# A change to a kernel

A Trainium2 kernel in Tile. Each change is traced through the code before it is run; then its result is given, and at the end why.

## The inputs

From the reference program:

~~~python
D_MODEL = 1024
BATCH = 1
SEQ = 1024
DEPTH = 1
GRID_W = 64
CTX_LEN = 256
N_HEADS = 8
QK_NOPE_DIM = 64
QK_ROPE_DIM = 32
V_HEAD_DIM = 64
QK_DIM = QK_NOPE_DIM + QK_ROPE_DIM
Q_LORA_RANK = 384
KV_LORA_RANK = 256
ROPE_BASE = 10000.0
Q_BLOCK = 128
LRU_WIDTH = 1280
LRU_BLOCKS = 10
LRU_BLOCK_W = LRU_WIDTH // LRU_BLOCKS
LRU_CONV_W = 4
LRU_C = 8.0
FFN_DIM = 2816
FFN_CONV_W = 3
EPS = 1e-6
OFF_KV = Q_LORA_RANK
OFF_KR = OFF_KV + KV_LORA_RANK
OFF_XB = OFF_KR + QK_ROPE_DIM
OFF_YB = OFF_XB + LRU_WIDTH
OFF_G = OFF_YB + LRU_WIDTH
IN_DIM = OFF_G + 2 * D_MODEL
kernel_name = "hybrid_mla_rglru_convffn_dit_block"
~~~

The reference program's inputs, by name, type and shape:

~~~text
x: float32 [1, 1024, 1024]
c: float32 [1, 1024]
ctx: float32 [1, 256, 1024]
c_ctx: float32 [1024]
w_mod: float32 [1, 1024, 6144]
b_mod: float32 [1, 6144]
norm1_g: float32 [1, 1024]
w_in: float32 [1, 1024, 5280]
b_gate: float32 [1, 2048]
q_norm_g: float32 [1, 384]
kv_norm_g: float32 [1, 256]
w_uq: float32 [1, 384, 768]
w_ukv: float32 [1, 256, 1024]
w_o_attn: float32 [1, 512, 1024]
lru_conv_w: float32 [1, 4, 1280]
lru_conv_b: float32 [1, 1280]
lru_w_a: float32 [1, 2, 10, 128, 128]
lru_b_a: float32 [1, 2, 1280]
lru_w_x: float32 [1, 2, 10, 128, 128]
lru_b_x: float32 [1, 2, 1280]
lru_lambda: float32 [1, 2, 1280]
w_o_lru: float32 [1, 1280, 1024]
w_out: float32 [1, 1024, 1024]
norm2_g: float32 [1, 1024]
w_up: float32 [1, 1024, 5632]
ffn_conv_w: float32 [1, 3, 2816]
ffn_conv_b: float32 [1, 2816]
w_down: float32 [1, 2816, 1024]
final_g: float32 [1024]
~~~

## The kernel

This version passes the check below. Parts that the changes do not touch are left out, as marked.

~~~python
from contextlib import ExitStack
import numpy as np
import concourse.bass as bass
import concourse.tile as tile
from concourse import bass_isa, mybir
from concourse.masks import make_identity
F32 = mybir.dt.float32
F32R = mybir.dt.float32r
AF = mybir.ActivationFunctionType
OP = mybir.AluOpType
PSUM = bass.MemoryType.PSUM
RED = bass_isa.ReduceOp
P = 128
D = 1024
T = 1024
C = 256
A = T + C
KT = D // P
H = 8
QK = 96
NOPE = 64
VD = 64
QL = 384
KVL = 256
W = 1280
NB = W // P
F = 2816
NF = F // P
GW = 64
EPS = 1e-6
SCALE = QK ** -0.5
SEGS = ((0, 512), (512, 512), (1024, 256))
M_KV, M_Q, M_XB, M_YB, M_GL = 0, 2, 5, 15, 25
_VECS = [
# ... lines 35 to 38 left out
_VOFF = {}
# ... lines 40 to 43 left out
NV = _n
class Block:
    def __init__(self, tc, a, out, dump=None, stop=99):
        self.tc, self.nc, self.a, self.out = tc, tc.nc, a, out
        self.dump = dump
        self.stop = stop
        self.uid = 0
    def name(self, s):
        self.uid += 1
        return f"{s}_{self.uid}"
    def split(self, src, hi, lo):
        self.nc.scalar.activation(hi, src, AF.Copy)
        self.nc.vector.tensor_tensor(lo, src, hi.bitcast(F32), op=OP.subtract)
    def fetch(self, src, n=D):
        raw = self.wp.tile([P, D], F32, tag="wraw", bufs=3, name=self.name("wraw"))
        self.nc.sync.dma_start(raw[:, :n], src)
        return raw
    def ahead(self, by=3000):
        return self.tc.high_priority(by)
    def load_w(self, src, n=D, raw=None):
        with self.ahead():
            return self._load_w(src, n, raw)
    def _load_w(self, src, n, raw):
        raw = self.fetch(src, n) if raw is None else raw
        hi = self.wp.tile([P, D], F32R, tag="whi", bufs=self.spare, name=self.name("whi"))
        lo = self.wp.tile([P, D], F32R, tag="wlo", bufs=self.spare, name=self.name("wlo"))
        self.split(raw[:, :n], hi[:, :n], lo[:, :n])
        return hi, lo
    def product(self, outs, wts, nk):
        nc = self.nc
        for k in range(nk):
            for j, (wp, rp) in enumerate(((0, 0), (0, 1), (1, 0))):
                for ps, rhs in outs:
                    nc.tensor.matmul(ps, wts(k, wp), rhs(k, rp),
                                     start=(k == 0 and j == 0), stop=(k == nk - 1 and j == 2))
    def vec(self, key, j=0):
        o, _ = _VOFF[key]
        return self.vecs[:, o + j:o + j + 1]
    def run(self):
        tc, nc, a = self.tc, self.nc, self.a
        dt = lambda s, n: tc.dram_tile(s, F32, name=n)
        self.qn_d = [dt([P, 2, T], f"qnd{j}") for j in range(4)]
        self.qr_d = [dt([P, 2, T], f"qrd{j}") for j in range(2)]
        self.k_d = [dt([P, 2, A], f"kd{j}") for j in range(4)]
        self.kr_d = dt([32, 2, A], "krd")
        self.v_d = [dt([P, 2, H, P], f"vd{b}") for b in range(A // P // 2)]
        self.lru_d = [dt([P, 2, T], f"lrud{n}") for n in range(NB)]
        self.gl_d = [dt([P, T], f"gld{n}") for n in range(16)]
        self.yb_d = [dt([P, T], f"ybd{n}") for n in range(KT)]
        self.x2_d = [dt([P, D], f"x2d{n}") for n in range(T // P)]
        self.sum_d = [dt([1, T], f"sumd{h}") for h in range(H - 1)]
        self.inv_d = [dt([1, T], f"invd{h}") for h in range(H - 1)]
        self.mod_d = [dt([1, D], f"modd{n}") for n in range(4)]
        self.ao_d = [dt([P, T], f"aod{n}") for n in range(4)]
        with ExitStack() as ctx:
            pool = lambda n, **k: tc.tile_pool(name=n, bufs=1, reuse_waits="tile", **k)
# ... lines 100 to 103 left out
            self.vecs = cp.tile([P, NV], F32, name="vecs")
            nc.sync.dma_start(self.vecs, a["vecs"])
            self.ident = cp.tile([P, P], F32, name="ident")
            make_identity(nc, self.ident)
            self.ones = cp.tile([P, 1], F32, name="ones")
            nc.vector.memset(self.ones, 1.0)
            self.eps = cp.tile([P, 1], F32, name="eps")
            nc.vector.memset(self.eps, EPS)
            with pool("h", side="right") as hp:
                self.big = lambda n, dt=F32R: hp.tile([P, T], dt, tag="big", bufs=2 * NB, name=n)
# ... lines 114 to 142 left out
    def hrhs(self, g):
        return lambda k, p: self.h[p][k][g]
    def start(self):
# ... lines 146 to 148 left out
        mod = cp.tile([P, 2, KT, 2], F32, name="mod1")
        amp = cp.tile([P, KT, 2], F32, name="amp1")
        cs = cp.tile([P, KT, 2], F32, name="cs")
# ... lines 152 to 155 left out
        with self.pool("st", side="right") as sp:
            wms, xs = [], []
            def mod_load(k):
                wms.append(sp.tile([P, KT, 2 * P], F32, tag="wm", bufs=4, name=f"wm{k}"))
                nc.sync.dma_start(wms[k], a["wmod1"][k])
            def row_load(t):
                xs.append(sp.tile([P, D], F32, tag="x", bufs=A // P, name=f"x{t}"))
                nc.sync.dma_start(xs[t], a["x"][t * P:(t + 1) * P, :] if t < T // P else a["ctx"][t * P - T:(t + 1) * P - T, :])
            def mod_chunk(k):
                zt = pp.tile([P, 3 * 512], F32, tag="z", bufs=2, name=f"modps{k}")
                ps, pt = zt[:2, :2 * P], zt[:, 512:516].rearrange("p (a b) -> p a b", a=2)
                for q in range(KT):
                    nc.tensor.matmul(ps, cs[:, q, :], wms[k][:, q, :], start=(q == 0), stop=(q == KT - 1))
                row = sp.tile([2, 2 * P], F32, tag="modrow", bufs=2, name=f"modrow{k}")
                nc.vector.tensor_copy(row, ps)
                for s in range(2):
                    nc.tensor.transpose(pt[:, s, :], row[:, s * P:(s + 1) * P], self.ident[:2, :2])
                nc.vector.tensor_scalar(mod[:, 0, k, :], pt[:, 0, :], self.vec("bsh1", k), None, op0=OP.add)
                nc.vector.tensor_scalar(mod[:, 1, k, :], pt[:, 1, :], self.vec("bsc1", k), 1.0, op0=OP.add, op1=OP.add)
                nc.vector.tensor_scalar(amp[:, k, :], mod[:, 1, k, :], self.vec("n1", k), None, op0=OP.mult)
            def rows(t):
                r = self.rowscale(sp, xs[t], self.stage("junk"))
                nc.vector.tensor_scalar(xs[t], xs[t], r, None, op0=OP.mult)
            def cols(g, k):
                c0, n = SEGS[g]
                j = 0 if g < 2 else 1
                ps = self.fp.tile([P, 512], F32, tag="f", bufs=2, name=f"tp{g}_{k}")
                for t in range(n // P):
                    nc.tensor.transpose(ps[:, t * P:(t + 1) * P], xs[c0 // P + t][:, k * P:(k + 1) * P], self.ident)
                self.modsplit(ps[:, :n], amp[:, k, j:j + 1], mod[:, 0, k, j:j + 1],
                              self.h[0][k][g], self.h[1][k][g], n)
# ... lines 187 to 200 left out
    def rowscale(self, pool, xt, junk):
        nc = self.nc
        ss = pool.tile([P, 1], F32, tag="ss", bufs=4, name=self.name("ss"))
        nc.scalar.activation(junk, xt, AF.Square, accum_out=ss)
        sd = pool.tile([P, 1], F32, tag="sd", bufs=4, name=self.name("sd"))
        nc.scalar.activation(sd, ss, AF.Sqrt, bias=self.eps, scale=1.0 / D)
        r = pool.tile([P, 1], F32, tag="rs", bufs=4, name=self.name("rs"))
        nc.vector.reciprocal(r, sd)
        return r
    def modsplit(self, ps, amp, sh, hi, lo, n):
        nc = self.nc
        tmp = self.stage("mtmp")
        nc.scalar.activation(tmp[:, :n], ps, AF.Identity, bias=sh, scale=amp)
        nc.vector.tensor_copy(hi, tmp[:, :n])
        nc.vector.tensor_tensor(lo, tmp[:, :n], hi.bitcast(F32), op=OP.subtract)
    def zproj(self, pp, m, nseg, raw=None):
        hi, lo = self.load_w(self.a["wz"][m], raw=raw)
        w = lambda k, p: (hi if p == 0 else lo)[:, k * P:(k + 1) * P]
        ps = pp.tile([P, 3 * 512], F32, tag="z", bufs=2, name=self.name("z"))
        outs = [(ps[:, c0:c0 + n], self.hrhs(g)) for g, (c0, n) in enumerate(SEGS[:nseg])]
        self.product(outs, w, KT)
        return ps
    def latent(self, sp, tag, j, nt, m, n, g_key, raw=None):
        nc = self.nc
        ps = self.zproj(self.pp, m + j, 3 if n == A else 2, raw)[:, :n]
        hi = sp.tile([P, n], F32R, tag=tag + "hi", bufs=nt, name=self.name(tag + "hi"))
        lo = sp.tile([P, n], F32R, tag=tag + "lo", bufs=nt, name=self.name(tag + "lo"))
        g = self.vec(g_key, j)
        nc.scalar.activation(hi, ps, AF.Copy, scale=g)
        nc.vector.scalar_tensor_tensor(lo, ps, g, hi.bitcast(F32), op0=OP.mult, op1=OP.subtract)
        s = sp.tile([P, A], F32, tag="sq", bufs=2, name=self.name("sq"))[:, :n]
        nc.scalar.activation(s, ps, AF.Square)
        return (hi, lo), s
    def norms(self, sp, sq, n, width):
        nc = self.nc
        m = n // P
        ps = self.fp.tile([P, 512], F32, tag="f", bufs=2, name=self.name("sums"))
        for j in range(m):
            nc.tensor.matmul(ps[:, j:j + 1], sq[:, j * P:(j + 1) * P], self.ones, start=True, stop=True)
        r = sp.tile([P, m], F32, name=self.name("r"))
        nc.scalar.activation(r, ps[:, :m], AF.Sqrt, bias=self.eps, scale=1.0 / width)
        nc.vector.reciprocal(r, r)
        ps = self.pp.tile([P, 3 * 512], F32, tag="z", bufs=2, name=self.name("norms"))
        for j in range(m):
            nc.tensor.matmul(ps[:, j * P:(j + 1) * P], r[:, j:j + 1].to_broadcast([P, P]), self.ident,
                             start=True, stop=True)
        rows = sp.tile([P, A], F32, tag="rb", bufs=1, name=self.name("rb"))[:, :n]
        nc.scalar.activation(rows, ps[:, :n], AF.Copy)
        return r, rows
    def latents(self):
        nc, a, pp = self.nc, self.a, self.pp
        half = A // 2
        with self.pool("lat") as sp:
            rings = ["stg"]
            def slot(i=[0]):
                i[0] += 1
                tag = rings[i[0] // 2 % len(rings)]
                return sp.tile([P, 2, half], F32R, tag=tag, bufs=2, name=self.name(tag))
            def store(src, dest, n, rows=P, by=None):
                for c0 in range(0, n, n // 2):
                    cut = slice(c0, c0 + n // 2)
                    x = src[:, cut]
                    if by is not None:
                        x = self.stage("nk")[:, :n // 2]
                        nc.vector.tensor_tensor(x, src[:, cut], by[:, cut], op=OP.mult)
                    st = slot()[:rows, :, :n // 2]
                    self.split(x, st[:, 0, :], st[:, 1, :])
                    nc.gpsimd.dma_start(dest[:, :, cut], st.bitcast(F32))
            kn, ks = zip(*[self.latent(sp, "k", j, 2, M_KV, A, "kvg", self.early[j]) for j in range(2)])
            nc.vector.tensor_tensor(ks[0], ks[0], ks[1], op=OP.add)
            cos = sp.tile([P, T], F32, name="cos")
            sin = sp.tile([P, T], F32, name="sin")
            nc.sync.dma_start(cos, a["cos"])
            nc.sync.dma_start(sin, a["sin"])
            rw = self.wp.tile([P, KT, 32], F32, tag="wraw", bufs=3, name="krraw")
            nc.sync.dma_start(rw, a["wkr"])
            rhl = self.wp.tile([P, KT, 96], F32R, tag="whi", bufs=self.spare, name="krw")
            nc.vector.memset(rhl[:, :, 64:96].bitcast(F32), 0.0)
            self.split(rw, rhl[:, :, 0:32], rhl[:, :, 32:64])
            ps = pp.tile([P, 3 * 512], F32, tag="z", bufs=2, name="krps")
            for k in range(KT):
                for p in range(2):
                    for g, (c0, n) in enumerate(SEGS):
                        nc.tensor.matmul(ps[:96, c0:c0 + n], rhl[:, k, :], self.hrhs(g)(k, p),
                                         start=(k == 0 and p == 0), stop=(k == KT - 1 and p == 1))
            kr = sp.tile([P, A], F32, tag="sq", bufs=2, name="kr")[:32]
            nc.scalar.activation(kr, ps[32:64, :A], AF.Copy)
            nc.vector.tensor_tensor(kr, kr, ps[0:32, :A], op=OP.add)
            self.rope(kr[:, :T], 32, cos, sin, self.stage("rot"))
            store(kr, self.kr_d, A, 32)
            kr_, kb = self.norms(sp, ks[0], A, KVL)
            uk = self.load_w(a["wuk"])
            qn, qs = [], None
            for j in range(4):
                if j < 3:
                    t, s = self.latent(sp, "q", j, 3, M_Q, T, "qg")
                    qn.append(t)
                    if qs is None:
                        qs = s
# ... lines 300 to 302 left out
                ps = pp.tile([P, 3 * 512], F32, tag="z", bufs=2, name=self.name("z"))
                outs = [(ps[:, c0:c0 + n], lambda k, p, c0=c0, n=n: kn[k][p][:, c0:c0 + n]) for c0, n in SEGS]
                self.product(outs, w, 2)
                store(ps[:, :A], self.k_d[j], A, by=kb)
            uv = self.load_w(a["wuv"])
            for b in range(A // P // 2):
                zp = pp.tile([P, 3 * 512], F32, tag="z", bufs=2, name=self.name("vps"))
                for t in range(2):
# ... lines 311 to 313 left out
                    self.product([(ps, lambda k, p: uv[p][:, k * 512:(k + 1) * 512])], sel, 2)
                    st = slot().rearrange("p a b -> p (a b)")[:, :H * P]
                    vt = st.rearrange("p (a e c) -> p a e c", a=4, e=2)
                    pv = ps.rearrange("p (a e c) -> p a e c", a=4, e=2)
                    r = kr_[:, i:i + 1]
                    for e in range(2):
                        hi = vt[:, :, e, 64 * e:64 * e + 64]
                        lo = vt[:, :, e, 64 - 64 * e:128 - 64 * e]
                        nc.scalar.activation(hi, pv[:, :, e, :], AF.Copy, scale=r)
                        nc.vector.scalar_tensor_tensor(lo, pv[:, :, e, :], r, hi.bitcast(F32), op0=OP.mult, op1=OP.subtract)
                    nc.gpsimd.dma_start(self.v_d[b][:, t], st.rearrange("p (a c) -> p a c", a=H).bitcast(F32))
                if b == 0:
                    _, qb = self.norms(sp, qs, T, QL)
                    rings.append("sq")
                if b % 2 == 0:
                    self.fill(b // 2 + 1)
            for i, j in enumerate((4, 0, 1, 5, 2, 3)):
# ... lines 331 to 333 left out
                ps = pp.tile([P, 3 * 512], F32, tag="z", bufs=2, name=self.name("z"))
                outs = [(ps[:, c0:c0 + n], lambda k, p, c0=c0, n=n: qn[k][p][:, c0:c0 + n]) for c0, n in SEGS[:2]]
                self.product(outs, w, 3)
                if j < 4:
                    store(ps[:, :T], self.qn_d[j], T, by=qb)
                else:
                    z = self.stage("zr")
                    nc.vector.tensor_tensor(z, ps[:, :T], qb, op=OP.mult)
                    self.rope(z, P, cos, sin, self.stage("rot"))
                    store(z, self.qr_d[j - 4], T)
    def rope(self, z, n, cos, sin, sw):
        nc = self.nc
        nc.vector.stream_shuffle(sw[:n], z, [(i + 16) % 32 for i in range(32)])
        nc.vector.tensor_tensor(sw[:n], sw[:n], sin[:n], op=OP.mult)
        nc.vector.tensor_tensor(z, z, cos[:n], op=OP.mult)
        nc.vector.tensor_tensor(z, z, sw[:n], op=OP.add)
    def lru(self):
# ... lines 351 to 355 left out
        e = cp.tile([P, n2], F32, name="sp_e")
        z = cp.tile([P, n2], F32, name="sp_z")
        z2 = cp.tile([P, n2], F32, name="sp_z2")
        sp4 = cp.tile([P, n2], F32, name="sp4")
        sp8 = cp.tile([P, n2], F32, name="sp8")
# ... lines 361 to 376 left out
        with self.pool("lru") as sp:
            late = self.late_mod(sp)
            T5 = lambda tag, n, dt=F32, bufs=1: sp.tile([P, A], dt, tag=tag, bufs=bufs, name=self.name(n))
            for b in range(NB):
                ps = self.zproj(pp, M_XB + b, 3)
                xc = T5("xc", "xc")
                cw = lambda k: self.vec("cw", 4 * b + k)
                for c0, n in ((0, T), (T, C)):
                    s, d = ps[:, c0:c0 + n], xc[:, c0:c0 + n]
                    nc.scalar.activation(d, s, AF.Identity, bias=self.vec("cb", b), scale=cw(2))
                    nc.vector.scalar_tensor_tensor(d[:, 2:], s[:, :n - 2], cw(0), d[:, 2:], op0=OP.mult, op1=OP.add)
# ... lines 388 to 392 left out
                gy = sp.tile([P, T], F32, tag="gy", bufs=1, name=self.name("gy"))
                nc.scalar.activation(gy, ps[:, :T], AF.Gelu_apprx_tanh)
                graw = sp.tile([P, 4, P], F32, tag="graw", bufs=1, name=self.name("graw"))
                nc.sync.dma_start(graw, a["wg"][b])
                ghi = sp.tile([P, 4, P], F32R, tag="ghi", bufs=1, name=self.name("ghi"))
                glo = sp.tile([P, 4, P], F32R, tag="glo", bufs=1, name=self.name("glo"))
                self.split(graw, ghi, glo)
                st = []
                for d in range(2):
                    res = []
                    for x in range(2):
                        pg = pp.tile([P, 3 * 512], F32, tag="z", bufs=2, name=self.name("g"))
                        outs = [(pg[:, c0:c0 + n], lambda k, p, c0=c0, n=n: (xh if p == 0 else xl)[:, c0:c0 + n])
                                for c0, n in SEGS]
                        self.product(outs, lambda k, p: (ghi if p == 0 else glo)[:, 2 * d + x, :], 1)
                        t = T5(("ta", "tb")[x], "gate", bufs=2)
                        nc.scalar.activation(t, pg[:, :A], AF.Sigmoid, bias=self.vec(("ba", "bx")[x], 2 * b + d))
                        res.append(t)
                    nc.vector.tensor_tensor(res[1], res[1], xc, op=OP.mult)
                    st.append(res)
                    next(late, None)
                for d in range(2):
                    r = st[d][0]
                    s = T5("tc", "s", bufs=2)
                    i = 2 * b + d
# ... lines 418 to 420 left out
                    nc.vector.tensor_scalar(r, s, -1.0, 1.0, op0=OP.mult, op1=OP.add)
                    nc.vector.scalar_tensor_tensor(s, s, 2.0, s, op0=OP.subtract, op1=OP.mult)
                    st[d].append(s)
                for d in range(2):
                    av, u, s = st[d]
                    nc.scalar.activation(s, s, AF.Sqrt, scale=-1.0)
                    nc.vector.tensor_tensor(u, u, s, op=OP.mult)
# ... lines 428 to 433 left out
                    next(late, None)
                hf, hb = st[0][2], st[1][2]
                nc.vector.tensor_tensor(hf[:, :T], hf[:, :T], hb[:, :T], op=OP.add)
                nc.vector.tensor_tensor(gy, gy, hf[:, :T], op=OP.mult)
                so = sp.tile([P, 2, T], F32R, tag="lo", bufs=1, name=self.name("lruo"))
                self.split(gy, so[:, 0, :], so[:, 1, :])
                nc.gpsimd.dma_start(self.lru_d[b], so.bitcast(F32))
                self.fill(3 + (b + 1) * 9 // NB if b < NB - 1 else 16)
            for _ in late:
                pass
    def attention(self):
        tc, nc, a = self.tc, self.nc, self.a
        sp, pp = self.ap, self.app
        QC = 256
        NT = A // P
        N = H * (T // QC)
        B5 = range(NT // 2)
        neg = sp.tile([P, P], F32R, name="neg")
        nc.vector.memset(neg.bitcast(F32), -1.0 / 64)
        oacc = pp.tile([P, 2, QC], F32, name="oacc")
        kv = {}
        class Rows:
            pass
        def heads(h):
            kts, vts = [], []
            for b in B5:
                kt = sp.tile([QK, 2, 2 * P], F32R, tag="k", bufs=10, name=f"k{h}_{b}")
                cols = slice(2 * P * b, 2 * P * (b + 1))
                nc.sync.dma_start(kt[:NOPE].bitcast(F32), self.k_d[h // 2][NOPE * (h % 2):NOPE * (h % 2 + 1), :, cols])
                nc.sync.dma_start(kt[NOPE:].bitcast(F32), self.kr_d[:, :, cols])
                kts.append(kt)
            for b in B5:
                vt = sp.tile([P, 2, P], F32R, tag="v", bufs=10, name=f"v{h}_{b}")
                nc.sync.dma_start(vt.bitcast(F32), self.v_d[b][:, :, h, :])
                vts.append(vt)
            kv[h] = kts, vts
        def rows(i):
            r = Rows()
            r.i, r.h, r.c = i, i // (T // QC), i % (T // QC)
            r.e = r.h % 2
            if r.c == 0:
                heads(r.h)
            r.k, r.v = kv[r.h]
            r.q = sp.tile([QK, 2, QC], F32R, tag="q", bufs=3, name=f"q{i}")
            cols = slice(r.c * QC, (r.c + 1) * QC)
            nc.sync.dma_start(r.q[:NOPE].bitcast(F32), self.qn_d[r.h // 2][NOPE * r.e:NOPE * (r.e + 1), :, cols])
            nc.sync.dma_start(r.q[NOPE:].bitcast(F32), self.qr_d[r.h // 4][32 * (r.h % 4):32 * (r.h % 4 + 1), :, cols])
            r.mx = sp.tile([P, 2, QC], F32, tag="mx", bufs=1, name=f"mx{i}")
            r.s, r.p, r.ph, r.pl = [], [], [], []
            return r
        def score(r, b):
            s = pp.tile([P, 2, QC], F32, tag="s", bufs=5, name=f"s{r.i}_{b}")
            for j in range(2):
                for i, (kp, qp) in enumerate(((0, 0), (0, 1), (1, 0))):
                    nc.tensor.matmul(s[:, j, :], r.k[b][:, kp, j * P:(j + 1) * P], r.q[:, qp, :],
                                     start=(j == 0 and i == 0), stop=False, skip_group_check=True)
            r.s.append(s)
        def peak(r, b):
            if b == 0:
                nc.scalar.activation(r.mx, r.s[0], AF.Copy)
            else:
                nc.vector.tensor_tensor(r.mx, r.s[b], r.mx, op=OP.max)
        def peak_all(r):
            r.m = sp.tile([P, QC], F32, tag="m", bufs=2, name=f"m{r.i}")
            nc.vector.tensor_tensor(r.m, r.mx[:, 0, :], r.mx[:, 1, :], op=OP.max)
            nc.gpsimd.partition_all_reduce(r.m, r.m, P, RED.max)
        def peak_parts(r):
            r.mf = sp.tile([P, QC], F32R, tag="mf", bufs=2, name=f"mf{r.i}")
            nc.vector.tensor_copy(r.mf, r.m)
            nc.vector.tensor_tensor(r.mf[64:], r.m[64:], r.mf[64:].bitcast(F32), op=OP.subtract)
        def less_peak(r, b):
            nc.tensor.matmul(r.s[b], neg, r.mf.unsqueeze(1).to_broadcast([P, 2, QC]), start=False, stop=True,
                             skip_group_check=True)
        def weight(r, b):
            p = sp.tile([P, 2, QC], F32, tag="p", bufs=5, name=f"p{r.i}_{b}")
            nc.scalar.activation(p, r.s[b], AF.Exp, scale=SCALE)
            r.p.append(p)
        def upper(r, b):
            t = sp.tile([P, 2, QC], F32R, tag="ph", bufs=5, name=f"ph{r.i}_{b}")
            nc.scalar.activation(t, r.p[b], AF.Copy)
            r.ph.append(t)
        def lower(r, b):
            t = sp.tile([P, 2, QC], F32R, tag="pl", bufs=5, name=f"pl{r.i}_{b}")
            nc.vector.tensor_tensor(t, r.p[b], r.ph[b].bitcast(F32), op=OP.subtract)
            r.pl.append(t)
        def add_a(r):
            r.acc = sp.tile([P, 2, QC], F32, tag="acc", bufs=1, name=f"acc{r.i}")
            nc.vector.tensor_tensor(r.acc, r.p[0], r.p[1], op=OP.add)
        def add_b(r):
            r.acb = sp.tile([P, 2, QC], F32, tag="acb", bufs=1, name=f"acb{r.i}")
            nc.gpsimd.tensor_tensor(r.acb, r.p[2], r.p[3], op=OP.add)
            nc.gpsimd.tensor_tensor(r.acb, r.acb, r.p[4], op=OP.add)
        def add_all(r):
            nc.vector.tensor_tensor(r.acc, r.acc, r.acb, op=OP.add)
            r.sm = sp.tile([P, QC], F32, tag="sm", bufs=2, name=f"sm{r.i}")
            nc.vector.tensor_tensor(r.sm, r.acc[:, 0, :], r.acc[:, 1, :], op=OP.add)
            nc.gpsimd.partition_all_reduce(r.sm, r.sm, P, RED.add)
            if r.h < H - 1:
                nc.sync.dma_start(self.sum_d[r.h][:, r.c * QC:(r.c + 1) * QC], r.sm[0:1])
        def value(r, b):
            r.o = oacc[:, r.i % 2, :]
            for j in range(2):
                for i, pt in enumerate((r.ph, r.pl)):
                    nc.tensor.matmul(r.o, r.v[b][:, j, :], pt[b][:, j, :],
                                     start=(b == 0 and j == 0 and i == 0), stop=(b == NT // 2 - 1 and j == 1 and i == 1),
                                     skip_group_check=True)
        def out_a(r):
            r.own, oth = slice(64 * r.e, 64 * r.e + 64), slice(64 - 64 * r.e, 128 - 64 * r.e)
            r.ao = sp.tile([P, QC], F32, tag="ao", bufs=2, name=f"ao{r.i}")
            nc.scalar.activation(r.ao[r.own], r.o[oth], AF.Copy)
        def out_b(r):
            o = r.ao[r.own]
            nc.vector.tensor_tensor(o, r.o[r.own], o, op=OP.add)
            if r.h < H - 1:
                nc.sync.dma_start(self.ao_d[r.h // 2][r.own, r.c * QC:(r.c + 1) * QC], o)
        def divide(r):
            cols = slice(r.c * QC, (r.c + 1) * QC)
            o = r.ao[r.own]
            nc.vector.reciprocal(r.sm[r.own], r.sm[r.own])
            if r.i < N - 1:
                nc.vector.tensor_tensor(o, o, r.sm[r.own], op=OP.mult)
                nc.gpsimd.dma_start(self.ao_d[r.h // 2][r.own, cols], o)
            else:
                nc.vector.tensor_tensor(raw[r.h // 2][r.own, cols], o, r.sm[r.own], op=OP.mult)
        def invert(r):
            if r.h < H - 1 and r.c == T // QC - 1:
                spread = lambda d: d.rearrange("o (p q) -> (o p) q", p=P)
                rs = sp.tile([P, T // P], F32, tag="rs", bufs=2, name=f"rs{r.h}")
                nc.sync.dma_start(rs, spread(self.sum_d[r.h]))
                nc.vector.reciprocal(rs, rs)
                nc.sync.dma_start(spread(self.inv_d[r.h]), rs)
        raw, inv = [], []
        def outputs_load():
            for j in range(4):
                raw.append(self.big(f"raw{j}", F32))
                inv.append(self.big(f"inv{j}", F32))
            for j in range(4):
                if j < 3:
                    nc.sync.dma_start(raw[j], self.ao_d[j])
                else:
                    nc.sync.dma_start(raw[j][:VD], self.ao_d[j][:VD])
                for e in range(2 if j < 3 else 1):
                    nc.sync.dma_start(inv[j][VD * e:VD * (e + 1)], self.inv_d[2 * j + e].to_broadcast([VD, T]))
            self.at = [(self.big(f"ah{j}"), self.big(f"al{j}")) for j in range(4)]
        def outputs(j):
            n = P if j < 3 else VD
            nc.vector.tensor_tensor(raw[j][:n], raw[j][:n], inv[j][:n], op=OP.mult)
        FIRST, LAST = 1, N - 0.5
        upto = lambda x: min(max(0, int(KT * 60 * (x - FIRST) / (LAST - FIRST))), KT * 60)
        lt, raws, parts, hold = self.lt, {}, {}, {}
        def project_f(m, j):
            if m < KT:
                raws[m, j] = self.fetch(a["wol"][m][:, 5 * P * j:5 * P * (j + 1)], 5 * P)
        def project_w(m, j):
            parts[m, j] = self._load_w(None, 5 * P, raws.pop((m, j)))
            project_f(m + 1, j)
        def project(u):
            m, v, q = u // 60, u // 15 % 4, u % 15
            j, g = v // 2, (v in (1, 2)) ^ (m % 2)
            if u % 60 == 0:
                hold["gb"] = self.stage("gb")
                nc.sync.dma_start(hold["gb"], self.gl_d[KT + m])
                hold["st"] = self.stage("yb")
            if j == 0 and q == 0:
                hold[g] = self.fp.tile([P, 512], F32, tag="f", bufs=2, name=f"f{u}")
            f = hold[g]
            hi, lo = parts[m, j]
            k, (wp, rp) = q // 3, ((0, 0), (0, 1), (1, 0))[q % 3]
            nc.tensor.matmul(f, (hi, lo)[wp][:, k * P:(k + 1) * P], lt[5 * j + k][rp][:, g * 512:(g + 1) * 512],
                             start=(j == 0 and q == 0), stop=(j == 1 and q == 14))
            if q < 14:
                return
            if j == 1:
                cut = slice(g * 512, (g + 1) * 512)
                d, gb = hold["st"][:, cut], hold["gb"][:, cut]
                after.append(lambda: nc.scalar.activation(d, f, AF.Copy))
                after.append(lambda: nc.gpsimd.tensor_tensor(d, d, gb, op=OP.mult))
            if v == 3:
                st = hold["st"]
                after.append(lambda: nc.gpsimd.dma_start(self.yb_d[m], st))
            if v % 2 == 1 and m + 1 < KT:
                after.append(lambda: project_w(m + 1, j))
        after = []
        share = lambda x, y: [project(u) for u in range(upto(x), upto(y))]
        with tc.manual_schedule(engines={mybir.EngineType.PE, mybir.EngineType.Activation, mybir.EngineType.DVE,
                                         mybir.EngineType.Pool}):
            cur = rows(0)
            def recurrence(lo, hi):
                for n in range(lo, hi):
                    for p in range(2):
                        t = self.lt[n][p] = self.big(f"l{n}_{p}")
                        tc.keep_in_program_order(nc.sync.dma_start(t.bitcast(F32), self.lru_d[n][:, p, :]))
            recurrence(0, 2)
            for b in B5:
                score(cur, b)
                peak(cur, b)
            project_f(0, 0)
            project_f(0, 1)
            project_w(0, 0)
            peak_all(cur)
            project_w(0, 1)
            peak_parts(cur)
            old = None
            waiting = []
            for i in range(N):
                new = rows(i + 1) if i + 1 < N else None
                if i < 3:
                    recurrence((2, 5, 8)[i], (5, 8, NB)[i])
                for b in B5:
                    less_peak(cur, b)
                if old is not None:
                    add_all(old)
                    out_b(old)
                    waiting.append(old)
                for b in (0, 1, 2):
                    weight(cur, b)
                if new is not None:
                    score(new, 0)
                    peak(new, 0)
                for b in (3, 4):
                    weight(cur, b)
                if new is not None:
                    for b in B5[1:]:
                        score(new, b)
                        peak(new, b)
                add_b(cur)
                if new is not None:
                    peak_all(new)
                for b in B5:
                    upper(cur, b)
                    lower(cur, b)
                while after:
                    after.pop(0)()
                share(i, i + 1)
                for b in B5:
                    value(cur, b)
                if new is not None:
                    peak_parts(new)
                if i == N - 1:
                    outputs(2)
                    outputs(3)
                add_a(cur)
                out_a(cur)
                if old is not None and old.h == H - 1:
                    divide(old)
                if len(waiting) > 1:
                    invert(waiting.pop(0))
                old, cur = cur, new
                if i == N - 3:
                    outputs_load()
                if i == N - 2:
                    outputs(0)
                    outputs(1)
            while after:
                after.pop(0)()
            add_all(old)
            nc.gpsimd.dma_start(raw[3][VD:, :T - QC], self.ao_d[3][VD:, :T - QC])
            out_b(old)
            for j in range(3):
                self.split(raw[j], *self.at[j])
            divide(old)
            self.split(raw[3], *self.at[3])
    def stage(self, n):
        return self.wp.tile([P, T], F32, tag="st", bufs=2, name=self.name(n))
    def fill(self, upto):
        nc = self.nc
        for m in range(self.gl_next, upto):
            hi, lo = self.load_w(self.a["wz"][M_GL + m])
            st = self.stage("gst")
            for g in range(2):
                ps = self.fp.tile([P, 512], F32, tag="f", bufs=2, name=self.name("f"))
                self.product([(ps, self.hrhs(g))], lambda k, p: (hi if p == 0 else lo)[:, k * P:(k + 1) * P], KT)
                nc.scalar.activation(st[:, g * 512:(g + 1) * 512], ps, AF.Sigmoid,
                                     bias=self.vec("bga" if m < 8 else "bgb", m % 8))
            nc.gpsimd.dma_start(self.gl_d[m], st)
        self.gl_next = max(upto, self.gl_next)
    def late_mod(self, sp):
        nc, a, tc = self.nc, self.a, self.tc
        for v in range(4):
            acc = sp.tile([P, D], F32, tag="macc", bufs=2, name=f"macc{v}")
            for k in range(KT):
                w = sp.tile([P, D], F32, tag="mw", bufs=2, name=f"mw{v}_{k}")
                nc.gpsimd.dma_start(w, a["wmod2"][v, k])
                if k == 0:
                    i = nc.vector.tensor_scalar(acc, w, self.cs[:, 0, 0:1], None, op0=OP.mult)
# ... lines 719 to 721 left out
                yield
            nc.gpsimd.partition_all_reduce(acc, acc, P, RED.add)
            bm = sp.tile([P, D], F32, tag="mw", bufs=2, name=f"bm{v}")[:1]
            nc.gpsimd.dma_start(bm, a["rows"][v:v + 1])
            nc.gpsimd.tensor_tensor(acc[:1], acc[:1], bm, op=OP.add)
            nc.gpsimd.dma_start(self.mod_d[v], acc[:1])
    def merge(self):
        tc, nc, a = self.tc, self.nc, self.a
        pp = self.dpp
        m2 = lambda dt, n: self.mp.tile([P, KT, 512], dt, tag="m2", bufs=4, name=n)
        self.g1r, self.g2r = (self.mp.tile([P, D], F32, name=f"g{v}r") for v in range(2))
        with self.pool("mrg", side="right") as sp:
            ld = lambda n: sp.tile([P, D], F32, tag="ld", bufs=4, name=n)
            at = self.at
            first = self.fetch(a["woa"][0], 4 * P)
            self.stage("place")
            nc.gpsimd.dma_start(self.g1r, self.mod_d[0].to_broadcast([P, D]))
            nc.gpsimd.dma_start(self.g2r, self.mod_d[3].to_broadcast([P, D]))
            self.late = self.mp.tile([P, 2 * KT], F32, name="mod2")
            for v in (1, 2):
                nc.gpsimd.dma_start(self.late[:, (v - 1) * KT:v * KT], self.mod_d[v].rearrange("o (k p) -> p (o k)", p=P))
            mg = [m2(F32, f"mg{g}") for g in range(2)]
            for m in range(KT):
                hi, lo = self.load_w(a["woa"][m], 4 * P, None if m else first)
                ps = pp.tile([P, T], F32, tag="z", bufs=3, name=f"ya{m}")
                outs = [(ps[:, c0:c0 + n], lambda k, p, c0=c0, n=n: at[k][p][:, c0:c0 + n]) for c0, n in SEGS[:2]]
                self.product(outs, lambda k, p: (hi if p == 0 else lo)[:, k * P:(k + 1) * P], 4)
                ga, yb = ld(f"ga{m}"), ld(f"yb{m}")
                nc.sync.dma_start(ga, self.gl_d[m])
                nc.sync.dma_start(yb, self.yb_d[m])
                nc.vector.tensor_tensor(ga, ga, ps, op=OP.mult)
                for g in range(2):
                    c = slice(g * 512, (g + 1) * 512)
                    nc.vector.tensor_tensor(mg[g][:, m, :], ga[:, c], yb[:, c], op=OP.add)
            wt = []
            for k in range(KT):
                raw = self.fetch(a["wout"][k])
                ts = (self.big(f"woh{k}"), self.big(f"wol{k}"))
                self.split(raw, *ts)
                wt.append(ts)
            o = _VOFF["n2"][0]
            amp = self.cp.tile([P, KT], F32, name="amp2")
            nc.vector.scalar_tensor_tensor(amp, self.late[:, KT:], 1.0, self.vecs[:, o:o + KT], op0=OP.add, op1=OP.mult)
            self.h2 = []
            for g in range(2):
                xs = []
                for t4 in range(4):
                    t = 4 * g + t4
                    ms = [self.wp.tile([P, KT, P], F32R, tag=("whi", "wlo")[p], bufs=self.spare, name=f"ms{p}_{t}") for p in range(2)]
# ... lines 771 to 774 left out
                    ps = pp.tile([P, D], F32, tag="z", bufs=3, name=f"yo{t}")
# ... lines 776 to 785 left out
                for k in range(KT):
                    ps = self.fp.tile([P, 512], F32, tag="f", bufs=2, name=f"tq{g}_{k}")
# ... lines 788 to 791 left out
    def ffn(self):
# ... lines 793 to 795 left out
        with self.pool("ffn", side="right") as sp:
            x2 = []
            for t in range(nt):
                xt = sp.tile([P, D], F32, name=f"x2_{t}")
# ... lines 800 to 804 left out
            def up(j, apart=False):
                hi, lo = self.load_w(a["wup"][j])
                ps = pp.tile([P, T], F32, tag="z", bufs=3, name=self.name("up"))
                outs = [(ps[:, c0:c0 + n], r) for c0, n, r in rhs]
                for o in [[x] for x in outs] if apart else [outs]:
                    self.product(o, lambda k, p: (hi if p == 0 else lo)[:, k * P:(k + 1) * P], KT)
                return ps
            G = 2
            for f0 in range(0, NF, G):
                acts, wds = [], []
                for f in range(f0, f0 + G):
# ... lines 816 to 824 left out
                    act = sp.tile([P, 2, T], F32R, tag="act", bufs=4, name=f"act{f}")
# ... lines 826 to 829 left out
                    wd = sp.tile([P, 2, D], F32R, tag="wd", bufs=4, name=f"wd{f}")
                    self.split(raw, wd[:, 0, :], wd[:, 1, :])
                    wds.append(wd)
                for t in range(nt):
                    for c0 in (0, 512):
                        ps = self.fp.tile([P, 512], F32, tag="f", bufs=2, name=self.name("dn"))
# ... lines 836 to 844 left out
def layout(i):
    f = np.ascontiguousarray
    def tiles(w):
        k, m = w.shape
        return f(w.reshape(k // P, P, m // P, P).transpose(2, 1, 0, 3))
    def col(v):
        return v.reshape(-1, P).T
# ... lines 852 to 878 left out
    def perdir(v):
        return v.reshape(2, NB, P).transpose(2, 1, 0).reshape(P, 2 * NB)
# ... lines 881 to 892 left out
    cid = np.tile(np.arange(GW), T // GW).astype(np.float32)
# ... lines 894 to 896 left out
    a["cos"] = f(np.tile(np.concatenate([cos, cos]), (4, 1)).astype(np.float32))
    a["sin"] = f(np.tile(np.concatenate([-sin, sin]), (4, 1)).astype(np.float32))
    return a
def kernel(**inputs):
    import concourse.bacc as bacc
    from concourse.bass_utils import run_bass_kernel_spmd
    arrays = layout({k: np.asarray(v) for k, v in inputs.items()})
    nc = bacc.Bacc("TRN2", target_bir_lowering=False, num_devices=1)
    aps = {k: nc.dram_tensor(f"in_{k}_dram", v.shape, F32, kind="ExternalInput").ap() for k, v in arrays.items()}
    out = nc.dram_tensor("out_0_dram", (T, D), F32, kind="ExternalOutput").ap()
    with tile.TileContext(nc) as tc:
        Block(tc, aps, out).run()
    r = run_bass_kernel_spmd(nc, [{f"in_{k}_dram": v for k, v in arrays.items()}], core_ids=[0])
    return r.results[0]["out_0_dram"].reshape(1, T, D)
~~~

## The check

Each version is built for the chip and then run in the instruction-level simulator with its race detector on. The run must end, and the outputs must be finite and agree with the reference within bounds. A version can fail by a data race, a semaphore race, a deadlock, NaN or inf, wrong values, a read of memory that it has not written, or a refusal by the build. The simulator fills memory that was never written with NaN and refuses most reads of bytes that still belong to an earlier tile. Tile gives a tile its slot at its first write; tiles of one tag take their slots in the order in which the code first writes them, while other ready work may be reordered; a deadlock over slots is found when the kernel is built. The race detector takes semaphore waits and drains, with what follows from them, as order. Queue order serves between TensorE's matmuls and transposes, except in the row-tile case below; on another engine it does not order a compute instruction's write after an earlier compute instruction's read, whatever the distance. It also counts as data races, when nothing orders them, two engines on one PSUM bank and 32-partition quadrant, reads included; two matmuls from different row tiles of one tiling mode into one bank and quadrant; and two Pool instructions in which different Q7 cores both read or both write the same 16 partitions, the cores being counted from each operand's start partition. A wait on an engine's compute instruction covers its earlier compute instructions. Most reads of SBUF or PSUM bytes last written under another tensor's name are refused, padding included.

## Change 1, to the kernel above

~~~diff
--- before.py
+++ after.py
@@ -85,7 +85,7 @@
         self.qn_d = [dt([P, 2, T], f"qnd{j}") for j in range(4)]
         self.qr_d = [dt([P, 2, T], f"qrd{j}") for j in range(2)]
         self.k_d = [dt([P, 2, A], f"kd{j}") for j in range(4)]
-        self.kr_d = dt([32, 2, A], "krd")
+        self.kr_d = dt([33, 2, A], "krd")
         self.v_d = [dt([P, 2, H, P], f"vd{b}") for b in range(A // P // 2)]
         self.lru_d = [dt([P, 2, T], f"lrud{n}") for n in range(NB)]
         self.gl_d = [dt([P, T], f"gld{n}") for n in range(16)]
@@ -287,7 +287,11 @@
             nc.scalar.activation(kr, ps[32:64, :A], AF.Copy)
             nc.vector.tensor_tensor(kr, kr, ps[0:32, :A], op=OP.add)
             self.rope(kr[:, :T], 32, cos, sin, self.stage("rot"))
-            store(kr, self.kr_d, A, 32)
+            store(kr, self.kr_d[:32], A, 32)
+            st = slot()[:1]
+            nc.vector.memset(st.bitcast(F32), -1.0)
+            for c0 in (0, half):
+                nc.gpsimd.dma_start(self.kr_d[32:, :, c0:c0 + half], st.bitcast(F32))
             kr_, kb = self.norms(sp, ks[0], A, KVL)
             uk = self.load_w(a["wuk"])
             qn, qs = [], None
@@ -448,8 +452,6 @@
         NT = A // P
         N = H * (T // QC)
         B5 = range(NT // 2)
-        neg = sp.tile([P, P], F32R, name="neg")
-        nc.vector.memset(neg.bitcast(F32), -1.0 / 64)
         oacc = pp.tile([P, 2, QC], F32, name="oacc")
         kv = {}
         class Rows:
@@ -457,7 +459,7 @@
         def heads(h):
             kts, vts = [], []
             for b in B5:
-                kt = sp.tile([QK, 2, 2 * P], F32R, tag="k", bufs=10, name=f"k{h}_{b}")
+                kt = sp.tile([QK + 1, 2, 2 * P], F32R, tag="k", bufs=10, name=f"k{h}_{b}")
                 cols = slice(2 * P * b, 2 * P * (b + 1))
                 nc.sync.dma_start(kt[:NOPE].bitcast(F32), self.k_d[h // 2][NOPE * (h % 2):NOPE * (h % 2 + 1), :, cols])
                 nc.sync.dma_start(kt[NOPE:].bitcast(F32), self.kr_d[:, :, cols])
@@ -471,22 +473,22 @@
             r = Rows()
             r.i, r.h, r.c = i, i // (T // QC), i % (T // QC)
             r.e = r.h % 2
-            if r.c == 0:
-                heads(r.h)
+            if i == 0 or r.c == 2 and r.h < H - 1:
+                heads(r.h + (i > 0))
             r.k, r.v = kv[r.h]
-            r.q = sp.tile([QK, 2, QC], F32R, tag="q", bufs=3, name=f"q{i}")
+            r.q = sp.tile([QK + 1, 2, QC], F32R, tag="q", bufs=3, name=f"q{i}")
             cols = slice(r.c * QC, (r.c + 1) * QC)
             nc.sync.dma_start(r.q[:NOPE].bitcast(F32), self.qn_d[r.h // 2][NOPE * r.e:NOPE * (r.e + 1), :, cols])
-            nc.sync.dma_start(r.q[NOPE:].bitcast(F32), self.qr_d[r.h // 4][32 * (r.h % 4):32 * (r.h % 4 + 1), :, cols])
+            nc.sync.dma_start(r.q[NOPE:QK].bitcast(F32), self.qr_d[r.h // 4][32 * (r.h % 4):32 * (r.h % 4 + 1), :, cols])
             r.mx = sp.tile([P, 2, QC], F32, tag="mx", bufs=1, name=f"mx{i}")
             r.s, r.p, r.ph, r.pl = [], [], [], []
             return r
         def score(r, b):
             s = pp.tile([P, 2, QC], F32, tag="s", bufs=5, name=f"s{r.i}_{b}")
             for j in range(2):
-                for i, (kp, qp) in enumerate(((0, 0), (0, 1), (1, 0))):
-                    nc.tensor.matmul(s[:, j, :], r.k[b][:, kp, j * P:(j + 1) * P], r.q[:, qp, :],
-                                     start=(j == 0 and i == 0), stop=False, skip_group_check=True)
+                for qp in range(2):
+                    nc.tensor.matmul(s[:, j, :], r.k[b][:QK, 0, j * P:(j + 1) * P], r.q[:QK, qp, :],
+                                     start=(j == 0 and qp == 0), stop=False, skip_group_check=True)
             r.s.append(s)
         def peak(r, b):
             if b == 0:
@@ -497,13 +499,12 @@
             r.m = sp.tile([P, QC], F32, tag="m", bufs=2, name=f"m{r.i}")
             nc.vector.tensor_tensor(r.m, r.mx[:, 0, :], r.mx[:, 1, :], op=OP.max)
             nc.gpsimd.partition_all_reduce(r.m, r.m, P, RED.max)
-        def peak_parts(r):
-            r.mf = sp.tile([P, QC], F32R, tag="mf", bufs=2, name=f"mf{r.i}")
-            nc.vector.tensor_copy(r.mf, r.m)
-            nc.vector.tensor_tensor(r.mf[64:], r.m[64:], r.mf[64:].bitcast(F32), op=OP.subtract)
+        def peak_row(r):
+            nc.vector.tensor_copy(r.q[QK:, 0, :], r.m[QK:QK + 1])
         def less_peak(r, b):
-            nc.tensor.matmul(r.s[b], neg, r.mf.unsqueeze(1).to_broadcast([P, 2, QC]), start=False, stop=True,
-                             skip_group_check=True)
+            for j in range(2):
+                nc.tensor.matmul(r.s[b][:, j, :], r.k[b][:, 1, j * P:(j + 1) * P], r.q[:, 0, :],
+                                 start=False, stop=(j == 1), skip_group_check=True)
         def weight(r, b):
             p = sp.tile([P, 2, QC], F32, tag="p", bufs=5, name=f"p{r.i}_{b}")
             nc.scalar.activation(p, r.s[b], AF.Exp, scale=SCALE)
@@ -606,14 +607,17 @@
             if j == 1:
                 cut = slice(g * 512, (g + 1) * 512)
                 d, gb = hold["st"][:, cut], hold["gb"][:, cut]
-                after.append(lambda: nc.scalar.activation(d, f, AF.Copy))
+                clear.append(lambda: nc.scalar.activation(d, f, AF.Copy))
                 after.append(lambda: nc.gpsimd.tensor_tensor(d, d, gb, op=OP.mult))
             if v == 3:
                 st = hold["st"]
                 after.append(lambda: nc.gpsimd.dma_start(self.yb_d[m], st))
             if v % 2 == 1 and m + 1 < KT:
                 after.append(lambda: project_w(m + 1, j))
-        after = []
+        clear, after = [], []
+        def settle(l):
+            while l:
+                l.pop(0)()
         share = lambda x, y: [project(u) for u in range(upto(x), upto(y))]
         with tc.manual_schedule(engines={mybir.EngineType.PE, mybir.EngineType.Activation, mybir.EngineType.DVE,
                                          mybir.EngineType.Pool}):
@@ -632,7 +636,7 @@
             project_w(0, 0)
             peak_all(cur)
             project_w(0, 1)
-            peak_parts(cur)
+            peak_row(cur)
             old = None
             waiting = []
             for i in range(N):
@@ -656,19 +660,19 @@
                     for b in B5[1:]:
                         score(new, b)
                         peak(new, b)
+                settle(clear)
                 add_b(cur)
                 if new is not None:
                     peak_all(new)
                 for b in B5:
                     upper(cur, b)
                     lower(cur, b)
-                while after:
-                    after.pop(0)()
                 share(i, i + 1)
                 for b in B5:
                     value(cur, b)
                 if new is not None:
-                    peak_parts(new)
+                    peak_row(new)
+                settle(after)
                 if i == N - 1:
                     outputs(2)
                     outputs(3)
@@ -684,8 +688,8 @@
                 if i == N - 2:
                     outputs(0)
                     outputs(1)
-            while after:
-                after.pop(0)()
+            settle(clear)
+            settle(after)
             add_all(old)
             nc.gpsimd.dma_start(raw[3][VD:, :T - QC], self.ao_d[3][VD:, :T - QC])
             out_b(old)
~~~

### Trace

1. The hunks, in order.
   - `kr_d` grows from 32 to 33 rows.
   - In `latents`, `store` targets `self.kr_d[:32]`. One extra `slot()` is set to -1.0 and sent by two Pool DMAs into row 32.
   - In `attention`, `neg` goes.
   - `kt` and `r.q` get 97 partitions (tags `k` with 10 slots, `q` with 3).
   - `heads` is called at `i == 0` and at `r.c == 2`.
   - `score` makes two products per half instead of three.
   - `peak_parts` becomes `peak_row`, which writes `r.q[QK:, 0, :]`; tag `mf` goes.
   - `less_peak` becomes two matmuls with K = 97.
   - In `project`, the copy out of PSUM goes to a new list `clear`; the multiply, store and `project_w` stay in `after`.
   - In the main loop, `settle(clear)` sits before `add_b`, and `settle(after)` moves behind `value` and `peak_row`. The tail settles both lists.

2. Is row 32 of `kr_d` written before it is read, and with the right shape? `slot()[:1]` is [1, 2, 640] with `half` = 640. The memset fills it, and the DMAs write `kr_d[32:, :, 0:640]` and `[..., 640:1280]`, each [1, 2, 640]. `kt[NOPE:]` covers partitions 64..96, which is 33 rows, matching `kr_d[:, :, cols]` = [33, 2, 256]. Both planes of row 96 hold -1. These bytes have a writer under their own name.

3. Does the extra slot upset the `rings` rotation? The counter shifts by one, so pairs split differently between `stg` and, after the append, `sq`. Each slot is written, stored and then free, with two buffers per tag. `sq` enters the ring only after `self.norms(sp, qs, T, QL)` has read `qs`. The shift only changes which tag serves which store.

4. `heads` by hand:
   - `rows(0)` loads head 0 into k slots 0..4.
   - `rows(2)`, traced in iteration 1, loads head 1 into 5..9.
   - `rows(6)`, traced in iteration 5, loads head 2 over head 0, whose last users are `less_peak` and `value` of row 3, in iteration 3.
   - `rows(26)` loads head 7; `rows(30)` has `r.h` = 7 and loads nothing.

   `kv[1]` exists from `rows(2)` and is first needed at `rows(4)`. The later use of `k` by `less_peak` therefore fits the ten slots, and so do the `v` tiles.

5. Do the score products still add up in PSUM? One `s` tile is 2 × 256 fp32 = 2 KiB, one bank. The `start` at j = 0, qp = 0 clears the whole bank's written-bits. The Trainium skill's PSUM page says a matmul without that flag overwrites where the bit is clear and adds where it is set, so j = 1 begins by overwriting. `less_peak` then adds lo·hi for rows 0..95 and -1·peak from row 96. All three products are present.

   The peak is taken before lo·hi and rounded once. It is one constant per query column, used for both the weights and their sum, so it cancels.

6. Is `peak_row` legal and read only where written? Source and destination both start at partition 96, both SBUF, on VectorE. It fills plane 0 of row 96. Plane 1 of that row is unwritten, but `score` reads `r.q[:QK, qp, :]` and `less_peak` reads `r.q[:, 0, :]`. `peak_row(cur)` precedes iteration 0's `less_peak`, and `peak_row(new)` precedes the next one. K = 96 and K = 97 both start at partition 0 and span more than 64 rows, so no pair of distinct row-tile positions arises. That hunk holds.

7. Now the two lists. `upto(x)` = int(480·(x-1)/30.5), giving 0, 15, 31, 47, 62, 78 for x = 1..6. So `share(1,2)` runs u = 0..14, `share(2,3)` 15..30, `share(3,4)` 31..46, `share(4,5)` 47..61.
   - u = 14 has j = 0, v = 0, q = 14: nothing is appended.
   - u = 29 has v = 1, j = 0: only `after` gets `project_w(1, 0)`.
   - u = 44 has v = 2, j = 1, q = 14, g = 1: `clear` gets the copy `d <- f`, and `after` gets `nc.gpsimd.tensor_tensor(d, d, gb, op=OP.mult)`. Here `d` is `hold["st"][:, 512:1024]`.

8. In which order do those two closures run? Iteration 3 runs, in text order: `settle(clear)`, `add_b(cur)`, `peak_all(new)`, `upper`/`lower`, `share(i, i + 1)`, `value`, `peak_row(new)`, `settle(after)`. The copy of u = 44 is appended during `share`, behind this iteration's `settle(clear)`, so it waits until iteration 4. The multiply of u = 44 is emitted by `settle(after)` in iteration 3.

   The Pool multiply is thus traced before the ScalarE copy that should produce its input. The old code kept both in one list in append order, copy first.

9. Could something else have written `d` by then? `hold["st"] = self.stage("yb")` at u = 0 is a fresh `[P, T]` tile of tag `st`. The only DMA there goes to `hold["gb"]`. The only writers of the `yb` tile are the copy in `clear` and the multiply itself. The multiply is therefore its first write, and it reads the same bytes as an input. A dependency tracker orders accesses as traced, so it makes the later copy wait on the multiply, never the reverse. The `st` slot held other stage tiles earlier (`gst`, `rot`, `nk`), so the bytes still belong to another tile.

10. The repeat at u = 59, v = 3, in `share(4,5)`: iteration 4's `settle(after)` multiplies columns 0..511 and issues the store to `yb_d[0]`. The matching copy is emitted in iteration 5, behind the store. So every `m` stores data without its product, apart from the first fault. The final share, for i = 31, reaches 480 capped; its `after` is settled in the loop and its copy only by the tail's `settle(clear)`, the same inversion.

11. Would a slot cycle stop the build first? The third `f` tile, at u = 60 in iteration 4, needs the bank freed by the u = 44 copy, which is emitted at iteration 4's `settle(clear)`, before that share. u = 75 falls in `share(5,6)`, after the u = 59 copy. The new `gb` tile at u = 60 waits on the u = 59 multiply, emitted later in iteration 4, but its DMA sits on the sync engine, outside the manual order. The next `yb` tile is first touched at u = 104 in iteration 7, after the old one's copy in iteration 5. No circle shows.

12. Weighing. The key row, the peak row, the PSUM accumulation and the head prefetch all close. The split of `after` inverts producer and consumer on every schedule, since the multiply precedes the copy in traced order. It is met first at u = 44 in iteration 3, as a Pool read of a `yb` tile nothing has written, in a slot with older tiles' bytes. Wrong values in `yb_d` would follow only if that read were let through. The forecast is a failure by a read of unwritten or foreign tile memory.

Verdict before the run: it reads memory that it has not written, or goes out of bounds (chance of passing: 3 in 100).

### Result

The version read memory that it had not written, or went out of bounds.

~~~text
RuntimeError: Attempt to read data for sbuf tensor yb_557_5352 (id: 629) accessed memory that's potentially conflicting with
  - gst_545_4957 (line 701, 
~~~

## Trying a fix

Steps 8 to 10 found this fault: the refused `yb_557_5352` is `hold["st"]`, in a slot last holding `gst_545_4957`. The message is cut after line 701. The multiply and the store must enter `after` only once `settle(clear)` has emitted their copy; both appends need it.

~~~diff
--- before.py
+++ after.py
@@ -609,8 +609,8 @@
                 d, gb = hold["st"][:, cut], hold["gb"][:, cut]
                 clear.append(lambda: nc.scalar.activation(d, f, AF.Copy))
-                after.append(lambda: nc.gpsimd.tensor_tensor(d, d, gb, op=OP.mult))
+                clear.append(lambda: after.append(lambda: nc.gpsimd.tensor_tensor(d, d, gb, op=OP.mult)))
             if v == 3:
                 st = hold["st"]
-                after.append(lambda: nc.gpsimd.dma_start(self.yb_d[m], st))
+                clear.append(lambda: after.append(lambda: nc.gpsimd.dma_start(self.yb_d[m], st)))
             if v % 2 == 1 and m + 1 < KT:
                 after.append(lambda: project_w(m + 1, j))
~~~

For u = 44 the copy now comes in iteration 4 before `add_b`, and its multiply behind `value` there; u = 59 follows with its store in iteration 5. The tail keeps that order. `gb` and `yb` are held longer in the two `st` slots, but the next `yb` is first written in iteration 8, so no circle shows. The weight loads stay put. A second fault in the peak row or the values remains possible. Chance of passing: 88 in 100.

The patched version passed the check.

The run confirms that the refused read is gone and the values agree; the patched version was not run on a chip, and no run tested the key-row or peak-row hunks alone. The patch cures the fault and keeps the whole change, though multiply and store come an iteration later than the change put them. "must enter `after` only once" is too strong: draining behind `value` only entries queued before `share` would also put the copy first (not run). "last holding" overreads "potentially conflicting with".

## Why change 1 failed

Dependencies follow the traced order, so no wait can reverse a consumer that is emitted before its producer. This rests on the code's emission order and on the stated check on earlier tiles' bytes. Before the change, one list in append order kept the copy ahead of the multiply and the store.

By the code a chip would be harmed too (not run): the gate would multiply stale bytes and the stored tile would be wrong.

The trace in hindsight. The forecast was right. Steps 8 and 9 decided it.

Step 10 is false in "every `m` stores data without its product". The v = 2 copy is emitted in the iteration after its share, ahead of the v = 3 store: for m = 0, u = 44's copy and u = 59's store both fall in iteration 4. That half would hold the ungated product; only the v = 3 half lacks it. No share holds both units. The patched version has neither fault, since multiply and store are appended after the copy.

Its passing run is consistent with steps 2 to 6, which it tested together and not one by one.

To carry over. When one queue of deferred closures is split into two that are drained at different points, run one append by hand through both drains and check that the producer is still emitted before its consumer.
